# A change to a kernel

A Trainium2 kernel in Tile for eight cores. Each change is traced through the code before it is run; then its result is given, and at the end why.

## The inputs

From the reference program:

~~~python
D_MODEL = 2048
BATCH = 1
SEQ = 256
DEPTH = 1
CHUNK = 64
D_MIX = 2 * D_MODEL
SSD_WIDTH = D_MIX // 2
SBA_WIDTH = D_MIX - SSD_WIDTH
SSD_HEAD_DIM = 64
SSD_HEADS = SSD_WIDTH // SSD_HEAD_DIM
SSD_GROUPS = 4
SSD_STATE = 128
SSD_CONV = 4
SBA_HEAD_DIM = 128
SBA_HEADS = SBA_WIDTH // SBA_HEAD_DIM
Q_BLOCK = 128
EPS = 1e-6
CONV_DIM = SSD_WIDTH + 2 * SSD_GROUPS * SSD_STATE
IN_SPLITS = (
    SSD_WIDTH,
    SSD_WIDTH + CONV_DIM,
    SSD_WIDTH + CONV_DIM + SSD_HEADS,
    SSD_WIDTH + CONV_DIM + SSD_HEADS + SBA_WIDTH,
    SSD_WIDTH + CONV_DIM + SSD_HEADS + 2 * SBA_WIDTH,
    SSD_WIDTH + CONV_DIM + SSD_HEADS + 3 * SBA_WIDTH,
)
IN_COLS = SSD_WIDTH + CONV_DIM + SSD_HEADS + 4 * SBA_WIDTH
kernel_name = "hybrid_ssd_stickbreaking_parallel_heads"
_drawn_inputs = setup_float32
def setup_float32(seed: int = 0) -> dict:
    key = jax.random.key(0)
    ks = jax.random.split(key, 12)
    f32 = jnp.float32
    x = jax.random.normal(ks[0], (BATCH, SEQ, D_MODEL), f32)
    norm_w = 1.0 + 0.02 * jax.random.normal(ks[1], (DEPTH, D_MODEL), f32)
    w_in = jax.random.normal(ks[2], (DEPTH, D_MODEL, IN_COLS), f32) * D_MODEL ** -0.5
    conv_w = jax.random.normal(ks[3], (DEPTH, SSD_CONV, CONV_DIM), f32) * SSD_CONV ** -0.5
    conv_b = 0.02 * jax.random.normal(ks[4], (DEPTH, CONV_DIM), f32)
    dt0 = jnp.exp(jax.random.uniform(ks[5], (DEPTH, SSD_HEADS), f32,
                                     math.log(1e-3), math.log(1e-1)))
    dt_bias = dt0 + jnp.log(-jnp.expm1(-dt0))
    a_log = jnp.log(jax.random.uniform(ks[6], (DEPTH, SSD_HEADS), f32, 1.0, 16.0))
    d_skip = 1.0 + 0.02 * jax.random.normal(ks[7], (DEPTH, SSD_HEADS), f32)
    ssd_norm_w = 1.0 + 0.02 * jax.random.normal(ks[8], (DEPTH, SSD_WIDTH), f32)
    w_out = jax.random.normal(ks[9], (DEPTH, D_MIX, D_MODEL), f32) * D_MIX ** -0.5
    final_norm_w = 1.0 + 0.02 * jax.random.normal(ks[10], (D_MODEL,), f32)
    return {"x": x, "norm_w": norm_w, "w_in": w_in, "conv_w": conv_w, "conv_b": conv_b,
            "dt_bias": dt_bias, "a_log": a_log, "d_skip": d_skip, "ssd_norm_w": ssd_norm_w,
            "w_out": w_out, "final_norm_w": final_norm_w}
def setup_float32(seed=0):
    import zlib
    import numpy as np
    out = dict(_drawn_inputs(seed))
    spreads = {}
    factors = {'norm_w': 2.933,
     'conv_b': 10.174,
     'd_skip': 61.008,
     'ssd_norm_w': 21.825,
     'final_norm_w': 8.18}
    for name, (base, spread) in spreads.items():
        noise = np.random.default_rng([zlib.crc32(name.encode()), seed]).standard_normal(out[name].shape)
        drawn = base * np.exp(spread * noise) if base else spread * noise
        out[name] = __import__('jax').numpy.asarray(drawn.astype(out[name].dtype))
    for name, factor in factors.items():
        out[name] = (out[name] * factor).astype(out[name].dtype)
    return out
def setup_inputs():
    return {k: jnp.asarray(v).astype(jnp.bfloat16) for k, v in setup_float32(0).items()}
~~~

## The kernel

This version passes the check below.

~~~python
import concourse.bass as bass
import concourse.tile as tile
from concourse import mybir
from concourse.libnrt import PhysicalAddress, get_dma_mask_from_physical
from concourse.libnrt_rust import logical_to_physical_core_id
from contextlib import ExitStack
BF = mybir.dt.bfloat16
F32 = mybir.dt.float32
ACT = mybir.ActivationFunctionType
ALU = mybir.AluOpType
ENG = mybir.EngineType
ALL = [list(range(8))]
EPS = 1e-6
D = 2048
NEG = -1e30
O_Z, O_X, O_B, O_C, O_DT, O_Q, O_K, O_V, O_G = (
    0, 2048, 4096, 4608, 5120, 5152, 7200, 9248, 11296)
def input_shard_spec():
    return {}
def route(arm, src, dst):
    node, base = arm.pa.node_id, arm.logical - arm.logical % 8
    a, b = (logical_to_physical_core_id(base + r, node) for r in (src, dst))
    pa = PhysicalAddress.from_phys(b, node_id=node)
    return dict(pid=pa.pnc, routing_id=pa.rid, dma_engine_mask=get_dma_mask_from_physical(a, b))
def kernel(tc, ins, outs):
    nc = tc.nc
    x, w_in, w_out = ins["x"], ins["w_in"], ins["w_out"]
    out = outs[0]
    V, S, G, P = nc.vector, nc.scalar, nc.gpsimd, nc.tensor
    with ExitStack() as es:
        cst = es.enter_context(tc.tile_pool(name="cst", bufs=1))
        wp = es.enter_context(tc.tile_pool(name="wp", bufs=1))
        sb = es.enter_context(tc.tile_pool(name="sb", bufs=1))
        rot = es.enter_context(tc.tile_pool(name="rot", bufs=2))
        pmm = es.enter_context(tc.tile_pool(name="pmm", bufs=3, space=bass.MemoryType.PSUM))
        pat = es.enter_context(tc.tile_pool(name="pat", bufs=3, space=bass.MemoryType.PSUM))
        psm = es.enter_context(tc.tile_pool(name="psm", bufs=2, space=bass.MemoryType.PSUM))
        def MM(out, lhsT, rhs, start, stop):
            P.matmul(out=out, lhsT=lhsT, rhs=rhs, start=start, stop=stop, skip_group_check=True)
        since, gate = [], []
        def after(later, earlier):
            tc.add_manual_dep(later, earlier.name, mybir.DependencyInfo(mybir.DependencyClass.NoSync, mybir.DependencyReason.DATA), reason="table order")
        def act(**kw):
            ins = S.activation(**kw).ins
            if kw["func"] in (ACT.Tanh, ACT.Ln):
                for g in gate:
                    after(ins, g)
                since.append(ins)
        def table(name):
            load = S.preload_act_table_set(name).ins
            for ins in since:
                after(load, ins)
            since.clear()
            gate[:] = [load]
        ident = cst.tile([128, 128], BF, name="ident")
        G.memset(ident[:], 1.0)
        G.affine_select(out=ident[:], in_=ident[:], pattern=[[-1, 128]], compare_op=ALU.is_equal, fill=0.0, base=0, channel_multiplier=1)
        ones = cst.tile([128, 128], BF, name="ones")
        V.memset(ones[:], 1.0)
        epst = cst.tile([128, 1], F32, name="epst")
        V.memset(epst[:], EPS)
        table("natural_log_exp_and_others")
        half = cst.tile([1, 2, 128], BF, name="half")
        G.memset(half[:], 0.0)
        G.memset(half[:, 0, 0:64], 0.5)
        G.memset(half[:, 1, 64:128], 0.5)
        xt = [sb.tile([128, D], BF, name=f"x{i}") for i in range(2)]
        nwr = cst.tile([16, 128], BF, name="nwr")
        S.dma_start(out=nwr[:], in_=ins["norm_w"][0, :].rearrange("(k p) -> k p", p=128))
        for c in range(2):
            for i in range(2):
                nc.sync.dma_start(out=xt[i][:, 1024 * c:1024 * c + 1024], in_=x[0, i * 128:i * 128 + 128, 1024 * c:1024 * c + 1024])
        pall = cst.tile([6, 3072], BF, name="pall")
        hall = cst.tile([1, 96], BF, name="hall")
        G.dma_start(out=hall[:, 0:32], in_=ins["dt_bias"][:, :])
        G.dma_start(out=hall[:, 32:64], in_=ins["a_log"][:, :])
        G.dma_start(out=hall[:, 64:96], in_=ins["d_skip"][:, :])
        G.dma_start(out=pall[0:4, :], in_=ins["conv_w"][0])
        G.dma_start(out=pall[4:5, :], in_=ins["conv_b"][:, :])
        G.dma_start(out=pall[5:6, 0:2048], in_=ins["ssd_norm_w"][:, :])
        sqall = sb.tile([128, 8, 2], F32, name="sqall")
        bcx = sb.tile([128, 2, 256], BF, name="bcx")
        mall = [sb.tile([128, 8, 256], BF, name=f"mall{i}") for i in range(4)]
        fin = [sb.tile([128, 2048], BF, name=f"fin{i}") for i in range(2)]
        fsq = [sb.tile([128, 8], F32, name=f"fsq{i}") for i in range(2)]
        for t in fin + fsq:
            G.memset(t[:].bitcast(F32) if t in fin else t[:], 1.0)
        shared = [sqall, bcx, *mall, *fin, *fsq]
        cc = es.enter_context(tc.collective(replica_groups=ALL, shared_outs=[t[:] for t in shared], sems=10))
        pid = nc.partition_id()
        grp = pid // 2
        obc = (pid % 2) * 512 + grp * 128
        wr = w_in[0].rearrange("(k p) c -> p k c", p=128)
        def wload(name, base, n, width, pieces=1, t=None):
            t = wp.tile([128, 16, width], BF, name=name) if t is None else t
            q = 16 // pieces
            for p in range(pieces):
                nc.sync.dma_start(out=t[:, q * p:q * p + q, 0:width], in_=wr[:, q * p:q * p + q, bass.ds(n * width + base, width)])
            return t
        wx = wload("wx", O_X, pid, 256, 4)
        wq = wload("wq", O_Q, pid, 256, 2)
        wvd = wp.tile([128, 16, 260], BF, name="wvd")
        nc.sync.dma_start(out=wvd[:, :, 256:260], in_=wr[:, :, bass.ds(pid * 4 + O_DT, 4)])
        wload("wv", O_V, pid, 256, 2, wvd)
        wbc = wp.tile([128, 16, 128], BF, name="wbc")
        nc.sync.dma_start(out=wbc[:], in_=wr[:, :, bass.ds(obc + O_B, 128)])
        wz = wload("wz", O_Z, pid, 256, 2)
        wk = wload("wk", O_K, pid, 256, 2)
        hT = sb.tile([128, 16, 256], BF, name="hT")
        nw = cst.tile([128, 16], F32, name="nw")
        ss = sb.tile([128, 2, 2], F32, name="ss")
        rs = sb.tile([128, 2], F32, name="rs")
        junk = sb.tile([128, 1024], BF, name="junk")
        junk2 = sb.tile([128, 1024], BF, name="junk2")
        wm = pmm.tile([128, 512], F32, name="wm", tag="pmm")
        def spare(n):
            for _ in range(n):
                MM(wm[:, 0:128], ones[:], ones[:], True, True)
        v_sb = sb.tile([128, 2, 256], BF, name="v")
        dtr = sb.tile([128, 2, 4], F32, name="dtr")
        RB = sb.tile([128, 256], F32, name="RB")
        diag = sb.tile([128, 2, 2, 128], BF, name="diag")
        hrow = cst.tile([1, 12], BF, name="hrow")
        prow = cst.tile([6, 384], BF, name="prow")
        pp = cst.tile([128, 3, 8], F32, name="pp")
        hpar = cst.tile([128, 16], F32, name="hpar")
        aexp = cst.tile([128, 4], F32, name="aexp")
        def proj(w, c0, ps):
            for k in range(16):
                MM(ps, w[:, k, c0:c0 + 128], hT[:, k, :], k == 0, k == 15)
        def ptile(name):
            return pmm.tile([128, 512], F32, name=name, tag="pmm")
        def square(i, kk, eng):
            src = xt[i][:, kk * 1024:kk * 1024 + 1024]
            if eng is S:
                act(out=junk[:], in_=src, func=ACT.Square, accum_out=ss[:, i, kk:kk + 1])
            else:
                V.scalar_tensor_tensor(out=junk2[:], in0=src, scalar=1.0, in1=src, op0=ALU.mult, op1=ALU.mult, accum_out=ss[:, i, kk:kk + 1])
        def scaled(i, kk, tp, eng):
            if eng is S:
                for k in range(8):
                    act(out=hT[:, kk * 8 + k, i * 128:(i + 1) * 128], in_=tp[:, k, :], func=ACT.Identity, scale=nw[:, kk * 8 + k:kk * 8 + k + 1])
            else:
                V.tensor_tensor(out=hT[:, kk * 8:kk * 8 + 8, i * 128:(i + 1) * 128], in0=tp[:], in1=nw[:, kk * 8:kk * 8 + 8].unsqueeze(2).to_broadcast([128, 8, 128]), op=ALU.mult)
        xbc = sb.tile([128, 3, 256], BF, name="xbc")
        def taps_in(ps):
            ux = rot.tile([128, 256], F32, name="ux")
            V.tensor_tensor(out=ux[:], in0=ps[:, 0:256], in1=RB[:], op=ALU.mult)
            return ux
        def taps_bias(ux, n):
            acc = rot.tile([128, 256], F32, name="acc")
            act(out=acc[:], in_=ux[:], func=ACT.Identity, scale=pp[:, n, 3:4], bias=pp[:, n, 4:5])
            return acc
        def tap(acc, ux, n, j):
            sh = 3 - j
            V.scalar_tensor_tensor(out=acc[:, sh:256], in0=ux[:, 0:256 - sh], scalar=pp[:, n, j:j + 1], in1=acc[:, sh:256], op0=ALU.mult, op1=ALU.add)
        def conv(tiles):
            uxs = [taps_in(ps) for ps, _ in tiles]
            accs = [taps_bias(ux, n) for ux, (_, n) in zip(uxs, tiles)]
            for j in (2, 1, 0):
                for acc, ux, (_, n) in zip(accs, uxs, tiles):
                    tap(acc, ux, n, j)
            return accs
        def silu2(dst, src):
            t = rot.tile([128, 256], F32, name="t")
            act(out=t[:], in_=src, func=ACT.Tanh, scale=0.5)
            return V.scalar_tensor_tensor(out=dst, in0=t[:], scalar=1.0, in1=src, op0=ALU.add, op1=ALU.mult)
        def conv_silu(acc, n):
            return silu2(xbc[:, n, :], acc[:])
        dt_ = sb.tile([128, 2, 4], F32, name="dt_")
        dth = sb.tile([128, 2, 4], F32, name="dth")
        daw = sb.tile([128, 2, 2, 96], BF, name="daw")
        G.memset(daw[:], 0.0)
        def time_steps():
            dab = sb.tile([128, 2, 4], F32, name="dab")
            act(out=dab[:], in_=dtr[:], func=ACT.Abs)
            act(out=dab[:], in_=dab[:], func=ACT.Exp, scale=-1.0)
            act(out=dab[:], in_=dab[:], func=ACT.Ln, bias=1.0)
            V.scalar_tensor_tensor(out=dt_[:], in0=dtr[:], scalar=0.0, in1=dab[:], op0=ALU.max, op1=ALU.add)
            da = sb.tile([128, 2, 4], F32, name="da")
            V.scalar_tensor_tensor(out=da[:], in0=dt_[:], scalar=-1.0, in1=aexp[:].unsqueeze(1).to_broadcast([128, 2, 4]), op0=ALU.mult, op1=ALU.mult)
            for c in range(3):
                V.tensor_copy(out=daw[:, 0, :, 32 * c:32 * c + 4], in_=da[:])
            dlo = sb.tile([128, 2, 4], F32, name="dlo")
            V.tensor_tensor(out=dlo[:], in0=da[:], in1=daw[:, 0, :, 0:4], op=ALU.subtract)
            for c in range(3):
                V.tensor_copy(out=daw[:, 1, :, 32 * c:32 * c + 4], in_=dlo[:])
            V.tensor_scalar(out=dth[:], in0=dt_[:], scalar1=0.5, scalar2=None, op0=ALU.mult)
        class Proj:
            def __init__(self, name, w, c0):
                self.ps, self.w, self.c0, self.k = ptile(name), w, c0, 0
            def go(self, n=16):
                for k in range(self.k, min(16, self.k + n)):
                    MM(self.ps[:, 0:256], self.w[:, k, self.c0:self.c0 + 128], hT[:, k, :], k == 0, k == 15)
                self.k += n
                return self.ps
        qk = sb.tile([128, 2, 2, 256], BF, name="qk")
        def to_qk(ps, s_, n):
            V.scalar_tensor_tensor(out=qk[:, s_, n, :], in0=ps[:, 0:256], scalar=(128.0 ** -0.5 if s_ == 0 else 1.0), in1=RB[:], op0=ALU.mult, op1=ALU.mult)
        G.tensor_copy(out=hrow[:].rearrange("p (a h) -> p a h", a=3), in_=hall[:].rearrange("p (a h) -> p a h", a=3)[:, :, bass.ds(pid * 4, 4)])
        G.tensor_copy(out=prow[:, 0:256], in_=pall[:, bass.ds(pid * 256, 256)])
        G.tensor_copy(out=prow[0:5, 256:384], in_=pall[0:5, bass.ds(obc + 2048, 128)])
        none = cst.tile([128, 128], BF, name="none")
        G.memset(none[:], -1.0)
        U = cst.tile([128, 384], BF, name="U")
        G.memset(U[:], 1.0)
        G.affine_select(out=U[:, 0:256], in_=U[:, 0:256], pattern=[[1, 256]], compare_op=ALU.is_ge, fill=0.0, base=0, channel_multiplier=-1)
        G.affine_select(out=U[:, 256:384], in_=U[:, 256:384], pattern=[[1, 128]], compare_op=ALU.is_ge, fill=0.0, base=0, channel_multiplier=-1)
        Un = cst.tile([128, 128], BF, name="Un")
        G.memset(Un[:], -1.0)
        G.affine_select(out=Un[:], in_=Un[:], pattern=[[1, 128]], compare_op=ALU.is_ge, fill=0.0, base=0, channel_multiplier=-1)
        selh = cst.tile([96, 4, 128], BF, name="selh")
        G.memset(selh[:], 0.0)
        for c in range(3):
            G.affine_select(out=selh[:], in_=selh[:], pattern=[[-1, 4], [0, 128]], compare_op=ALU.not_equal, fill=1.0, base=-32 * c, channel_multiplier=1)
        xp = sb.tile([128, 2, 2, 2, 128], BF, name="xp")
        G.memset(xp[:], 0.0)
        msba = cst.tile([128, 128], BF, name="msba")
        G.memset(msba[:], 0.0)
        G.affine_select(out=msba[:], in_=msba[:], pattern=[[1, 128]], compare_op=ALU.is_gt, fill=NEG, base=0, channel_multiplier=-1)
        Lneg = cst.tile([128, 128], BF, name="Lneg")
        G.memset(Lneg[:], -1.0)
        G.affine_select(out=Lneg[:], in_=Lneg[:], pattern=[[-1, 128]], compare_op=ALU.is_ge, fill=0.0, base=0, channel_multiplier=1)
        xres = []
        for i in range(2):
            t = cst.tile([128, 256], BF, name=f"xres{i}")
            G.tensor_copy(out=t[:], in_=xt[i][:, bass.ds(pid * 256, 256)])
            xres.append(t)
        cut = sb.tile([96, 256], BF, name="cut")
        ncum = sb.tile([128, 8], F32, name="ncum")
        def running_sums():
            cup = psm.tile([96, 256], F32, name="cup", tag="psm")
            ncp = psm.tile([128, 8], F32, name="ncp", tag="psm")
            for u in range(2):
                MM(cup[:], daw[:, u, 0, :], U[:, 0:256], u == 0, False)
                MM(cup[:, 128:256], daw[:, u, 1, :], U[:, 0:128], False, u == 1)
            for u in range(2):
                MM(ncp[:, 0:4], Un[:], daw[:, u, 0, 0:4], u == 0, False)
                MM(ncp[:, 4:8], Un[:], daw[:, u, 1, 0:4], False, False)
                MM(ncp[:, 4:8], none[:], daw[:, u, 0, 0:4], False, u == 1)
            return cup, ncp
        def split_sums(cup, ncp):
            cur = sb.tile([96, 256], F32, name="cur")
            S.copy(out=cut[:], in_=cup[:])
            yield
            V.tensor_copy(out=ncum[:], in_=ncp[:])
            V.tensor_tensor(out=cur[:], in0=cup[:], in1=cut[:], op=ALU.subtract)
            S.copy(out=cut[32:64, :], in_=cur[32:64, :])
            S.copy(out=cut[64:96, :], in_=cur[64:96, :])
            yield
            V.tensor_tensor(out=cut[64:96, :], in0=cur[64:96, :], in1=cut[64:96, :], op=ALU.subtract)
        def x_token_major():
            for b in range(2):
                tp = psm.tile([128, 2, 128], BF, name="xtp", tag="psm")
                for n in range(2):
                    P.transpose(out=tp[:, n, :], in_=xbc[:, n, b * 128:(b + 1) * 128], identity=ident[:])
                for h in range(4):
                    pr, hh = h // 2, h % 2
                    act(out=xp[:, b, pr, hh, 64 * hh:64 * hh + 64], in_=tp[:, pr, 64 * hh:64 * hh + 64], func=ACT.Identity, scale=dth[:, b, h:h + 1])
        with tc.manual_schedule(engines={ENG.PE, ENG.Activation, ENG.DVE}):
            spare(21)
            pt = psm.tile([128, 64], BF, name="pt", tag="psm")
            P.transpose(out=pt[:, 0:16], in_=nwr[:], identity=ident[0:16, 0:16])
            V.tensor_copy(out=nw[:], in_=pt[:, 0:16])
            square(0, 0, S)
            square(1, 0, S)
            for kk in range(2):
                for i in range(2):
                    pool, tag = (pmm, "pmm") if i == kk == 1 else (pat, "pat")
                    tp = pool.tile([128, 8, 128], BF, name="tp", tag=tag)
                    for k in range(8):
                        P.transpose(out=tp[:, k, :], in_=xt[i][:, (kk * 8 + k) * 128:(kk * 8 + k + 1) * 128], identity=ident[:])
                    spare(2)
                    scaled(i, kk, tp, S if (kk, i) == (1, 0) else V)
            square(0, 1, S)
            square(1, 1, V)
            V.tensor_tensor(out=rs[:], in0=ss[:, :, 0], in1=ss[:, :, 1], op=ALU.add)
            act(out=rs[:], in_=rs[:], func=ACT.Ln, scale=1.0 / D, bias=epst[:])
            act(out=rs[:], in_=rs[:], func=ACT.Exp, scale=-0.5)
            px = [ptile("px") for _ in range(2)]
            for q in range(4):
                for n in range(2):
                    for k in range(4 * q, 4 * q + 4):
                        MM(px[n][:, 0:256], wx[:, k, 128 * n:128 * n + 128], hT[:, k, :], k == 0, k == 15)
            q0 = Proj("pq", wq, 0)
            q0.go(4)
            for i in range(2):
                V.tensor_scalar(out=diag[:, 0, i, :], in0=ident[:], scalar1=rs[:, i:i + 1], scalar2=None, op0=ALU.mult)
                V.scalar_tensor_tensor(out=diag[:, 1, i, :], in0=ident[:], scalar=rs[:, i:i + 1], in1=diag[:, 0, i, :], op0=ALU.mult, op1=ALU.subtract)
            pt2 = psm.tile([128, 3, 8], BF, name="pt2", tag="psm")
            for n in range(3):
                r = 6 if n < 2 else 5
                P.transpose(out=pt2[:, n, 0:r], in_=prow[0:r, 128 * n:128 * n + 128], identity=ident[0:r, 0:r])
            hp = pat.tile([128, 16], F32, name="hp", tag="pat")
            dsk = hrow[:, 8:12].rearrange("p (j h) -> p h j", h=2)
            MM(hp[:, 0:12], ones[0:1, :], hrow[:], True, False)
            MM(hp[:, 12:14], half[:, 0, :], dsk[:, 0, :], False, False)
            MM(hp[:, 12:14], half[:, 1, :], dsk[:, 1, :], False, True)
            V.tensor_copy(out=pp[:, :, 0:5], in_=pt2[:, :, 0:5])
            V.tensor_scalar(out=pp[:, 0:2, 5:6], in0=pt2[:, 0:2, 5:6], scalar1=0.5, scalar2=None, op0=ALU.mult)
            V.tensor_copy(out=hpar[:, 0:14], in_=hp[:, 0:14])
            rbp = psm.tile([128, 256], F32, name="rbp", tag="psm")
            for u in range(2):
                MM(rbp[:], ones[:], diag[:, u].rearrange("p i t -> p (i t)"), u == 0, u == 1)
            S.copy(out=RB[:], in_=rbp[:])
            act(out=aexp[:], in_=hpar[:, 4:8], func=ACT.Exp)
            accs = conv([(px[0], 0), (px[1], 1)])
            to_qk(q0.go(12), 0, 0)
            table("exp_and_others")
            for n in range(2):
                conv_silu(accs[n], n)
            table("natural_log_exp_and_others")
            to_qk(Proj("pq", wq, 128).go(16), 0, 1)
            pv = [pat.tile([128, 260], F32, name="pv", tag="pat") for _ in range(2)]
            for kk in range(2):
                for i in range(2):
                    for k in range(8 * kk, 8 * kk + 8):
                        MM(pv[i][:], hT[:, k, i * 128:(i + 1) * 128], wvd[:, k, :], k == 0, k == 15)
            for i in range(2):
                V.scalar_tensor_tensor(out=dtr[:, i, :], in0=pv[i][:, 256:260], scalar=rs[:, i:i + 1], in1=hpar[:, 0:4], op0=ALU.mult, op1=ALU.add)
            time_steps()
            table("exp_and_others")
            bc = Proj("pbc", wbc, 0)
            bc.go(16)
            z0 = Proj("pz", wz, 0)
            sums = running_sums()
            split = split_sums(*sums)
            z0.go(8)
            ux = taps_in(bc.ps)
            next(split)
            acc = taps_bias(ux, 2)
            next(split)
            tap(acc, ux, 2, 2)
            tap(acc, ux, 2, 1)
            for _ in split:
                pass
            tap(acc, ux, 2, 0)
            x_token_major()
            made = conv_silu(acc, 2).ins
        def gather(dst, src, sem):
            cc.remote_dma_broadcast_einops(dst[:], src, remote_sem=cc.sems[sem], repeat="R p f -> S p R f")
            cc.wait_inc(cc.sems[sem], 16, acquire=[dst[:]])
        def sigmoid(dst, src):
            V.tensor_scalar(out=src, in0=src, scalar1=-40.0, scalar2=None, op0=ALU.max)
            act(out=dst, in_=src, func=ACT.Exp, scale=-1.0)
            act(out=dst, in_=dst, func=ACT.Ln, bias=1.0)
            act(out=dst, in_=dst, func=ACT.Exp, scale=-1.0)
        decs = []
        def decay(h):
            sg = pat.tile([128, 256], F32, name="sg", tag="pat")
            MM(sg[:], selh[:, h, :], cut[:], True, True)
            seg = rot.tile([128, 2, 128], F32, name="seg")
            for b in range(2):
                V.tensor_scalar(out=seg[:, b, :], in0=sg[:, 128 * b:128 * b + 128], scalar1=ncum[:, 4 * b + h:4 * b + h + 1], scalar2=0.0, op0=ALU.add, op1=ALU.min)
            dec = sb.tile([128, 384], BF, name=f"dec{h}")
            act(out=dec[:, 128:256], in_=sg[:, 128:256], func=ACT.Exp, bias=ncum[:, h:h + 1])
            act(out=dec[:].rearrange("p (b c) -> p b c", b=3)[:, 0:3:2, :], in_=seg[:], func=ACT.Exp)
            decs.append(dec)
        cbm = sb.tile([128, 384], BF, name="cbm")
        ms = []
        def swap_bc():
            for arm in tc.SwitchCoreId([ENG.Pool]):
                rank = arm.logical % 8
                pair = [rank - rank % 2, rank - rank % 2 + 1]
                for r in pair:
                    cc.remote_dma(bcx[:, rank % 2, :], xbc[:, 2, :], remote_sem=cc.sems[7], **route(arm, rank, r))
                total = sum(route(arm, r, rank)["dma_engine_mask"].bit_count() for r in pair)
                cc.wait_inc(cc.sems[7], total, acquire=[bcx[:]])
        def c_times_b():
            cbp = psm.tile([128, 384], F32, name="cbp", tag="psm")
            MM(cbp[:, 0:256], bcx[:, 0, 0:128], bcx[:, 1, :], True, False)
            MM(cbp[:, 256:384], bcx[:, 0, 128:256], bcx[:, 1, 128:256], False, True)
            V.scalar_tensor_tensor(out=cbm[:], in0=cbp[:], scalar=0.25, in1=U[:], op0=ALU.mult, op1=ALU.mult)
            for h in range(4):
                dec = decs[h]
                m = sb.tile([128, 384], BF, name=f"m{h}")
                V.tensor_tensor(out=m[:], in0=dec[:], in1=cbm[:], op=ALU.mult)
                ms.append(m)
        yps, yts = [], []
        def ssd_out(h):
            pr, hh = h // 2, h % 2
            if hh == 0:
                yps.append(pat.tile([128, 256], F32, name="yp", tag="pat"))
            yp, m = yps[pr], ms[h]
            MM(yp[:], xp[:, 0, pr, hh, :], m[:, 0:256], hh == 0, False)
            MM(yp[:, 128:256], xp[:, 1, pr, hh, :], m[:, 256:384], False, hh == 1)
            if hh == 1:
                yt = sb.tile([128, 256], F32, name=f"yt{pr}")
                V.scalar_tensor_tensor(out=yt[:], in0=xbc[:, pr, :], scalar=hpar[:, 12 + pr:13 + pr], in1=yp[:], op0=ALU.mult, op1=ALU.add)
                yts.append(yt)
        zs, sphs, osb = [], [], []
        def scores(h):
            z = pat.tile([128, 384], F32, name="z", tag="pat")
            MM(z[:, 0:256], qk[:, 1, h, 0:128], qk[:, 0, h, :], True, False)
            MM(z[:, 256:384], qk[:, 1, h, 128:256], qk[:, 0, h, 128:256], False, False)
            MM(z[:, 0:128], ident[:], msba[:], False, False)
            MM(z[:, 256:384], ident[:], msba[:], False, False)
            zs.append(z)
            a = rot.tile([128, 384], F32, name="a")
            act(out=a[:], in_=z[:], func=ACT.Abs)
            act(out=a[:], in_=a[:], func=ACT.Exp, scale=-1.0)
            act(out=a[:], in_=a[:], func=ACT.Ln, bias=1.0)
            sp = rot.tile([128, 384], F32, name="sp")
            V.scalar_tensor_tensor(out=sp[:], in0=z[:], scalar=0.0, in1=a[:], op0=ALU.max, op1=ALU.add)
            sph = rot.tile([128, 2, 384], BF, name="sph")
            V.tensor_copy(out=sph[:, 0], in_=sp[:])
            V.tensor_tensor(out=sph[:, 1], in0=sp[:], in1=sph[:, 0], op=ALU.subtract)
            sphs.append(sph)
        wts = []
        def later_sums(h):
            z, sph = zs[h], sphs[h]
            for u in range(2):
                MM(z[:, 0:256], Lneg[:], sph[:, u, 0:256], False, False)
                MM(z[:, 128:256], none[:], sph[:, u, 256:384], False, False)
                MM(z[:, 256:384], Lneg[:], sph[:, u, 256:384], False, u == 1)
            wt = rot.tile([128, 384], BF, name="wt")
            act(out=wt[:], in_=z[:], func=ACT.Exp)
            wts.append(wt)
        def attend(h):
            o = psm.tile([128, 256], F32, name="o", tag="psm")
            MM(o[:], v_sb[:, 0, 128 * h:128 * h + 128], wts[h][:, 0:256], True, False)
            MM(o[:, 128:256], v_sb[:, 1, 128 * h:128 * h + 128], wts[h][:, 256:384], False, True)
            ob = sb.tile([128, 256], F32, name=f"osb{h}")
            V.tensor_copy(out=ob[:], in_=o[:])
            osb.append(ob)
        ysq = sb.tile([128, 2, 256], BF, name="ysq")
        mix = sb.tile([128, 4, 256], BF, name="mix")
        zgs, sent = [], []
        def zgate(ps):
            zt = rot.tile([128, 256], F32, name="zt")
            V.tensor_tensor(out=zt[:], in0=ps[:, 0:256], in1=RB[:], op=ALU.mult)
            zg = rot.tile([128, 256], F32, name="zg")
            silu2(zg[:], zt[:])
            zgs.append(zg)
        def ygate(pr):
            sent.append(V.scalar_tensor_tensor(out=mix[:, pr, :], in0=yts[pr][:], scalar=pp[:, pr, 5:6], in1=zgs[pr][:], op0=ALU.mult, op1=ALU.mult).ins)
            gather(mall[pr], mix[:, pr, :], 1 + pr)
            yg = rot.tile([128, 256], F32, name="yg")
            G.tensor_tensor(out=yg[:], in0=yts[pr][:], in1=zgs[pr][:], op=ALU.mult)
            act(out=ysq[:, pr, :], in_=yg[:], func=ACT.Square, scale=0.5)
        rb = sb.tile([128, 2, 4], F32, name="rb")
        sqc = sb.tile([128, 2], F32, name="sqc")
        def square_sums():
            sqp = psm.tile([128, 2], F32, name="sqp", tag="psm")
            for i in range(2):
                for pr in range(2):
                    MM(sqp[:, i:i + 1], ysq[:, pr, 128 * i:128 * i + 128], ones[:, 0:1], i == pr == 0, i == pr == 1)
            sent.append(V.tensor_copy(out=sqc[:], in_=sqp[:]).ins)
            gather(sqall, sqc[:], 0)
        def group_norm():
            V.tensor_reduce(out=rb[:], in_=sqall[:].rearrange("p (g c) i -> p i g c", c=2), axis=mybir.AxisListType.X, op=ALU.add)
            act(out=rb[:], in_=rb[:], func=ACT.Ln, scale=1.0 / 512, bias=epst[:])
            act(out=rb[:], in_=rb[:], func=ACT.Exp, scale=-0.5)
        def ggate(ps, n):
            gt = rot.tile([128, 256], F32, name="gt")
            V.tensor_tensor(out=gt[:], in0=ps[:, 0:256], in1=RB[:], op=ALU.mult)
            gs = rot.tile([128, 256], F32, name="gs")
            sigmoid(gs[:], gt[:])
            og = rot.tile([128, 256], F32, name="og")
            V.tensor_tensor(out=og[:], in0=osb[n][:], in1=gt[:], op=ALU.mult)
            V.tensor_tensor(out=mix[:, 2 + n, :], in0=og[:], in1=gs[:], op=ALU.mult)
            gather(mall[2 + n], mix[:, 2 + n, :], 3 + n)
        es.enter_context(tc.manual_schedule(engines={ENG.PE}))
        def late(load, first):
            tc.add_manual_dep(load.ins, first.name, mybir.DependencyInfo(mybir.DependencyClass.Sync, mybir.DependencyReason.DATA), reason="behind the exchange")
        wg = wp.tile([128, 16, 256], BF, name="wg")
        wo = wp.tile([128, 32, 256], BF, name="wo")
        fw = cst.tile([128, 256], BF, name="fw")
        wor = w_out[0].rearrange("(k p) c -> p k c", p=128)
        def load_wg(c):
            return nc.sync.dma_start(out=wg[:, 8 * c:8 * c + 8, :], in_=wr[:, 8 * c:8 * c + 8, bass.ds(pid * 256 + O_G, 256)])
        def load_wo(c):
            return nc.sync.dma_start(out=wo[:, 16 * c:16 * c + 16, :], in_=wor[:, 16 * c:16 * c + 16, bass.ds(pid * 256, 256)])
        load_wg(0)
        late(load_wg(1), made)
        late(load_wo(0), made)
        for i in range(2):
            act(out=v_sb[:, i, :], in_=pv[i][:, 0:256], func=ACT.Identity, scale=rs[:, i:i + 1])
        z0.go(8)
        swap_bc()
        zgate(z0.ps)
        z1 = Proj("pz", wz, 128)
        for h in range(4):
            decay(h)
            z1.go(4)
        zgate(z1.ps)
        table("natural_log_exp_and_others")
        c_times_b()
        k0 = Proj("pk", wk, 0)
        to_qk(k0.go(16), 1, 0)
        k1 = Proj("pk", wk, 128)
        k1.go(4)
        ssd_out(0)
        ssd_out(1)
        ygate(0)
        k1.go(4)
        scores(0)
        k1.go(4)
        ssd_out(2)
        ssd_out(3)
        ygate(1)
        to_qk(k1.go(4), 1, 1)
        g0 = Proj("pg", wg, 0)
        g0.go(8)
        scores(1)
        g0.go(8)
        square_sums()
        late(load_wo(1), sent[2])
        late(nc.sync.dma_start(out=fw[:], in_=ins["final_norm_w"][bass.ds(pid * 256, 256)].unsqueeze(0).to_broadcast([128, 256])), sent[2])
        later_sums(0)
        g1 = Proj("pg", wg, 128)
        g1.go(6)
        attend(0)
        ggate(g0.ps, 0)
        group_norm()
        g1.go(4)
        later_sums(1)
        g1.go(6)
        attend(1)
        ggate(g1.ps, 1)
        po = [ptile("po") for _ in range(2)]
        part = [sb.tile([128, 256], F32, name=f"part{i}") for i in range(2)]
        psum = [sb.tile([128, 256], BF, name=f"psum{i}") for i in range(2)]
        def ssd_group(g):
            pool, tag = (pat, "pat") if g < 3 else (psm, "psm")
            ps = pool.tile([128, 2, 256], F32, name="psg", tag=tag)
            for i in range(2):
                for j in range(4):
                    r, n = 2 * g + j // 2, j % 2
                    MM(ps[:, i, :], mall[n][:, r, i * 128:(i + 1) * 128], wo[:, 2 * r + n, :], i == j == 0, i == 1 and j == 3)
            for i in range(2):
                dst = psum[i] if g == 3 else part[i]
                src = part[i] if g else xres[i]
                V.scalar_tensor_tensor(out=dst[:], in0=ps[:, i, :], scalar=rb[:, i, g:g + 1], in1=src[:], op0=ALU.mult, op1=ALU.add)
        def outproj(i, n):
            for r in range(8):
                MM(po[i][:, 0:256], mall[n][:, r, i * 128:(i + 1) * 128], wo[:, 14 + 2 * r + n, :], n == 2 and r == 0, n == 3 and r == 7)
        fos = []
        def weigh(i):
            fo = sb.tile([128, 256], BF, name=f"fo{i}")
            fq = sb.tile([128, 1], F32, name=f"fq{i}")
            hq = rot.tile([128, 256], BF, name="hq")
            act(out=hq[:], in_=po[i][:, 0:256], func=ACT.Square, accum_out=fq[:])
            V.tensor_tensor(out=fo[:], in0=po[i][:, 0:256], in1=fw[:], op=ALU.mult)
            fos.append((fo, fq))
        def to_rank0(i):
            fo, fq = fos[i]
            for arm in tc.SwitchCoreId([ENG.Pool]):
                rank = arm.logical % 8
                cc.remote_dma(fsq[i][:, rank:rank + 1], fq[:], remote_sem=cc.sems[8 + i], **route(arm, rank, 0))
                cc.remote_dma(fin[i][:, 256 * rank:256 * rank + 256], fo[:], remote_sem=cc.sems[5 + i], **route(arm, rank, 0))
                if rank == 0:
                    total = sum(route(arm, r, 0)["dma_engine_mask"].bit_count() for r in range(8))
                    cc.wait_inc(cc.sems[8 + i], total, acquire=[fsq[i][:]])
                    cc.wait_inc(cc.sems[5 + i], total, acquire=[fin[i][:]])
        tots = []
        def statistic(i):
            tot = sb.tile([128, 1], F32, name=f"tot{i}")
            V.tensor_reduce(out=tot[:], in_=fsq[i][:], axis=mybir.AxisListType.X, op=ALU.add)
            act(out=tot[:], in_=tot[:], func=ACT.Ln, scale=1.0 / D, bias=epst[:])
            act(out=tot[:], in_=tot[:], func=ACT.Exp, scale=-0.5)
            tots.append(tot)
        def store(i):
            tot = tots[i]
            for c0, c1, c2 in ((0, 768, 768), (768, 1536, 2048)):
                ob = sb.tile([128, c2 - c0], BF, name=f"ob{i}{c0}")
                V.tensor_scalar(out=ob[:, 0:c1 - c0], in0=fin[i][:, c0:c1], scalar1=tot[:], scalar2=None, op0=ALU.mult)
                if c2 > c1:
                    act(out=ob[:, c1 - c0:c2 - c0], in_=fin[i][:, c1:c2], func=ACT.Identity, scale=tot[:])
                nc.sync.dma_start(out=out[0, i * 128:(i + 1) * 128, c0:c2], in_=ob[:])
        for g in range(4):
            ssd_group(g)
        es.enter_context(tc.manual_schedule(engines={ENG.PE, ENG.Activation, ENG.DVE}))
        for i in range(2):
            outproj(i, 2)
            MM(po[i][:, 0:256], ident[:], psum[i][:], False, False)
            outproj(i, 3)
            if i == 0:
                weigh(0)
        to_rank0(0)
        statistic(0)
        weigh(1)
        to_rank0(1)
        store(0)
        statistic(1)
        store(1)
~~~

## The check

Each version is built for the chip and then run in the instruction-level simulator with its race detector on. The run must end, and the outputs must be finite and agree with the reference within bounds. A version can fail by a data race, a semaphore race, a deadlock, NaN or inf, wrong values, a read of memory that it has not written, or a refusal by the build. The simulator fills memory that was never written with NaN and refuses most reads of bytes that still belong to an earlier tile. Tile gives a tile its slot at its first write; tiles of one tag take their slots in the order in which the code first writes them, while other ready work may be reordered; a deadlock over slots is found when the kernel is built. The race detector takes semaphore waits and drains, with what follows from them, as order. Queue order serves between TensorE's matmuls and transposes, except in the row-tile case below; on another engine it does not order a compute instruction's write after an earlier compute instruction's read, whatever the distance. It also counts as data races, when nothing orders them, two engines on one PSUM bank and 32-partition quadrant, reads included; two matmuls from different row tiles of one tiling mode into one bank and quadrant; and two Pool instructions in which different Q7 cores both read or both write the same 16 partitions, the cores being counted from each operand's start partition. A wait on an engine's compute instruction covers its earlier compute instructions. Most reads of SBUF or PSUM bytes last written under another tensor's name are refused, padding included.

## Change 1, to the kernel above

~~~diff
--- before.py
+++ after.py
@@ -46,6 +46,7 @@
                 for g in gate:
                     after(ins, g)
                 since.append(ins)
+            return ins
         def table(name):
             load = S.preload_act_table_set(name).ins
             for ins in since:
@@ -297,7 +298,7 @@
             MM(hp[:, 12:14], half[:, 0, :], dsk[:, 0, :], False, False)
             MM(hp[:, 12:14], half[:, 1, :], dsk[:, 1, :], False, True)
             V.tensor_copy(out=pp[:, :, 0:5], in_=pt2[:, :, 0:5])
-            V.tensor_scalar(out=pp[:, 0:2, 5:6], in0=pt2[:, 0:2, 5:6], scalar1=0.5, scalar2=None, op0=ALU.mult)
+            V.tensor_scalar(out=pp[:, 0:2, 5:6], in0=pt2[:, 0:2, 5:6], scalar1=0.5 * 512.0 ** 0.5, scalar2=None, op0=ALU.mult)
             V.tensor_copy(out=hpar[:, 0:14], in_=hp[:, 0:14])
             rbp = psm.tile([128, 256], F32, name="rbp", tag="psm")
             for u in range(2):
@@ -340,11 +341,6 @@
         def gather(dst, src, sem):
             cc.remote_dma_broadcast_einops(dst[:], src, remote_sem=cc.sems[sem], repeat="R p f -> S p R f")
             cc.wait_inc(cc.sems[sem], 16, acquire=[dst[:]])
-        def sigmoid(dst, src):
-            V.tensor_scalar(out=src, in0=src, scalar1=-40.0, scalar2=None, op0=ALU.max)
-            act(out=dst, in_=src, func=ACT.Exp, scale=-1.0)
-            act(out=dst, in_=dst, func=ACT.Ln, bias=1.0)
-            act(out=dst, in_=dst, func=ACT.Exp, scale=-1.0)
         decs = []
         def decay(h):
             sg = pat.tile([128, 256], F32, name="sg", tag="pat")
@@ -388,7 +384,7 @@
                 yt = sb.tile([128, 256], F32, name=f"yt{pr}")
                 V.scalar_tensor_tensor(out=yt[:], in0=xbc[:, pr, :], scalar=hpar[:, 12 + pr:13 + pr], in1=yp[:], op0=ALU.mult, op1=ALU.add)
                 yts.append(yt)
-        zs, sphs, osb = [], [], []
+        zs, sphs, os_ = [], [], []
         def scores(h):
             z = pat.tile([128, 384], F32, name="z", tag="pat")
             MM(z[:, 0:256], qk[:, 1, h, 0:128], qk[:, 0, h, :], True, False)
@@ -414,15 +410,13 @@
                 MM(z[:, 128:256], none[:], sph[:, u, 256:384], False, False)
                 MM(z[:, 256:384], Lneg[:], sph[:, u, 256:384], False, u == 1)
             wt = rot.tile([128, 384], BF, name="wt")
-            act(out=wt[:], in_=z[:], func=ACT.Exp)
+            since.append(act(out=wt[:], in_=z[:], func=ACT.Exp))
             wts.append(wt)
         def attend(h):
             o = psm.tile([128, 256], F32, name="o", tag="psm")
             MM(o[:], v_sb[:, 0, 128 * h:128 * h + 128], wts[h][:, 0:256], True, False)
             MM(o[:, 128:256], v_sb[:, 1, 128 * h:128 * h + 128], wts[h][:, 256:384], False, True)
-            ob = sb.tile([128, 256], F32, name=f"osb{h}")
-            V.tensor_copy(out=ob[:], in_=o[:])
-            osb.append(ob)
+            os_.append(o)
         ysq = sb.tile([128, 2, 256], BF, name="ysq")
         mix = sb.tile([128, 4, 256], BF, name="mix")
         zgs, sent = [], []
@@ -448,32 +442,33 @@
             sent.append(V.tensor_copy(out=sqc[:], in_=sqp[:]).ins)
             gather(sqall, sqc[:], 0)
         def group_norm():
-            V.tensor_reduce(out=rb[:], in_=sqall[:].rearrange("p (g c) i -> p i g c", c=2), axis=mybir.AxisListType.X, op=ALU.add)
-            act(out=rb[:], in_=rb[:], func=ACT.Ln, scale=1.0 / 512, bias=epst[:])
-            act(out=rb[:], in_=rb[:], func=ACT.Exp, scale=-0.5)
+            pairs = sqall[:].rearrange("p (g c) i -> p c i g", c=2)
+            G.tensor_tensor(out=rb[:], in0=pairs[:, 0], in1=pairs[:, 1], op=ALU.add)
+            G.tensor_scalar(out=rb[:], in0=rb[:], scalar1=512 * EPS, scalar2=-0.5, op0=ALU.add, op1=ALU.pow)
         def ggate(ps, n):
             gt = rot.tile([128, 256], F32, name="gt")
             V.tensor_tensor(out=gt[:], in0=ps[:, 0:256], in1=RB[:], op=ALU.mult)
-            gs = rot.tile([128, 256], F32, name="gs")
-            sigmoid(gs[:], gt[:])
+            th = rot.tile([128, 256], F32, name="th")
+            act(out=th[:], in_=gt[:], func=ACT.Tanh, scale=0.5)
             og = rot.tile([128, 256], F32, name="og")
-            V.tensor_tensor(out=og[:], in0=osb[n][:], in1=gt[:], op=ALU.mult)
-            V.tensor_tensor(out=mix[:, 2 + n, :], in0=og[:], in1=gs[:], op=ALU.mult)
+            V.scalar_tensor_tensor(out=og[:], in0=os_[n][:], scalar=0.5, in1=gt[:], op0=ALU.mult, op1=ALU.mult)
+            V.scalar_tensor_tensor(out=mix[:, 2 + n, :], in0=th[:], scalar=1.0, in1=og[:], op0=ALU.add, op1=ALU.mult)
             gather(mall[2 + n], mix[:, 2 + n, :], 3 + n)
         es.enter_context(tc.manual_schedule(engines={ENG.PE}))
         def late(load, first):
             tc.add_manual_dep(load.ins, first.name, mybir.DependencyInfo(mybir.DependencyClass.Sync, mybir.DependencyReason.DATA), reason="behind the exchange")
         wg = wp.tile([128, 16, 256], BF, name="wg")
         wo = wp.tile([128, 32, 256], BF, name="wo")
-        fw = cst.tile([128, 256], BF, name="fw")
+        fwb = cst.tile([128, 256], BF, name="fwb")
+        fw = cst.tile([128, 256], F32, name="fw")
         wor = w_out[0].rearrange("(k p) c -> p k c", p=128)
         def load_wg(c):
             return nc.sync.dma_start(out=wg[:, 8 * c:8 * c + 8, :], in_=wr[:, 8 * c:8 * c + 8, bass.ds(pid * 256 + O_G, 256)])
-        def load_wo(c):
-            return nc.sync.dma_start(out=wo[:, 16 * c:16 * c + 16, :], in_=wor[:, 16 * c:16 * c + 16, bass.ds(pid * 256, 256)])
+        def load_wo(k0, k1):
+            return nc.sync.dma_start(out=wo[:, k0:k1, :], in_=wor[:, k0:k1, bass.ds(pid * 256, 256)])
         load_wg(0)
         late(load_wg(1), made)
-        late(load_wo(0), made)
+        late(load_wo(0, 16), made)
         for i in range(2):
             act(out=v_sb[:, i, :], in_=pv[i][:, 0:256], func=ACT.Identity, scale=rs[:, i:i + 1])
         z0.go(8)
@@ -499,15 +494,17 @@
         ssd_out(2)
         ssd_out(3)
         ygate(1)
+        late(load_wo(16, 24), sent[1])
         to_qk(k1.go(4), 1, 1)
         g0 = Proj("pg", wg, 0)
         g0.go(8)
         scores(1)
         g0.go(8)
         square_sums()
-        late(load_wo(1), sent[2])
-        late(nc.sync.dma_start(out=fw[:], in_=ins["final_norm_w"][bass.ds(pid * 256, 256)].unsqueeze(0).to_broadcast([128, 256])), sent[2])
+        late(load_wo(24, 32), sent[2])
+        late(nc.sync.dma_start(out=fwb[:], in_=ins["final_norm_w"][bass.ds(pid * 256, 256)].unsqueeze(0).to_broadcast([128, 256])), sent[2])
         later_sums(0)
+        table("exp_and_others")
         g1 = Proj("pg", wg, 128)
         g1.go(6)
         attend(0)
@@ -519,6 +516,7 @@
         attend(1)
         ggate(g1.ps, 1)
         po = [ptile("po") for _ in range(2)]
+        G.tensor_scalar(out=fw[:], in0=fwb[:], scalar1=float(D) ** 0.5, scalar2=None, op0=ALU.mult)
         part = [sb.tile([128, 256], F32, name=f"part{i}") for i in range(2)]
         psum = [sb.tile([128, 256], BF, name=f"psum{i}") for i in range(2)]
         def ssd_group(g):
@@ -557,8 +555,7 @@
         def statistic(i):
             tot = sb.tile([128, 1], F32, name=f"tot{i}")
             V.tensor_reduce(out=tot[:], in_=fsq[i][:], axis=mybir.AxisListType.X, op=ALU.add)
-            act(out=tot[:], in_=tot[:], func=ACT.Ln, scale=1.0 / D, bias=epst[:])
-            act(out=tot[:], in_=tot[:], func=ACT.Exp, scale=-0.5)
+            G.tensor_scalar(out=tot[:], in0=tot[:], scalar1=D * EPS, scalar2=-0.5, op0=ALU.add, op1=ALU.pow)
             tots.append(tot)
         def store(i):
             tot = tots[i]
~~~

### Trace

1. Hunks in order.
- `act` returns `ins`.
- `pp[:, 0:2, 5:6]` is scaled by `0.5 * 512.0 ** 0.5`.
- `sigmoid` is removed.
- `osb` becomes `os_`, which holds PSUM tiles `o` (tag `psm`, two slots); the copy to SBUF goes.
- `since.append` now records the Exp that writes `wt`.
- `group_norm` becomes two Pool instructions on `sqall` and `rb`.
- `ggate` uses Tanh with tags `gt`, `th`, `og`.
- `fw` is split into `fwb` (BF) and `fw` (F32).
- `load_wo` takes bounds; a third load hangs on `sent[1]`.
- `table("exp_and_others")` is added after `later_sums(0)`.
- A Pool multiply makes `fw`.
- `statistic` finishes on Pool.

2. `act` and the tables. Can an ACTIVATE run under a set without its function? The last loaded set before the new call is `natural_log_exp_and_others`. The Ln users after it are `scores(0)` and `scores(1)`, both traced before `table("exp_and_others")`, so both Ln instructions are in `since` and the load follows them. The Lns of `group_norm` and `statistic` are gone. The two Tanhs of `ggate` are traced after the call and take `gate`, the new load. The `zgate` Tanhs were traced before the natural-log load and remain ahead of it. Exp is free to fall on either side: the Trainium skill's ScalarE page lists exp as the anchor of one set and as a member of the other, and tanh in `exp_and_others`. Square, Identity and Abs already run under both sets in the printed order.

3. Does the recorded `wt` Exp make a cycle? The load waits for `wt` of head 0, which needs `later_sums(0)` on PE, which needs `sph` of head 0. None of these needs a Tanh behind the load. Head 1's Exp is appended after the load and no later table call uses it. No cycle closes.

4. Scale of the group norm. The old factor was (s/512 + eps)^-0.5. The new one is (s + 512·eps)^-0.5, smaller by sqrt(512), about 22.63. Column 5 of `pp` is read only in `ygate`, for `mix[:, pr, :]`, and is now larger by the same 22.63. `ysq` comes from `yg`, which does not use column 5, so the statistic is unchanged. In `ssd_group` the product `ps * rb` is unchanged, and neither `xres` nor the attention half carries the factor. The values agree.

5. `group_norm` indices. `sqall` is [128, 8, 2]; "p (g c) i -> p c i g" with c=2 gives [128, 2, 2, 4]. `pairs[:, 0]` is [128, 2, 4], and element (i, g) is rank 2g, token block i; `pairs[:, 1]` is rank 2g+1. For g=0 ranks 0 and 1 are added, for g=3 ranks 6 and 7. `rb` is [128, 2, 4] and is read as `rb[:, i, g:g + 1]`. All operands are SBUF fp32, legal for Pool. `sqall` is acquired by `cc.wait_inc(cc.sems[0], 16, ...)` ahead of the read.

6. Pool pair hazards. The second instruction reads and writes `rb`, written by the first. The Trainium skill's GPSIMD page warns that one core may read what another wrote in the preceding instruction. Here every operand starts at partition 0 and spans 128, so core k touches only 16k to 16k+15 in both, and Tile tracks the dependency through `rb`. The base of the power is a sum of squares plus 5.12e-4, so it is positive; no NaN arises. Whether Pool takes `ALU.pow` the Trainium skill does not say; nothing printed forbids it, so a residual build risk stays.

7. `ggate` arithmetic. Formerly o·gt·sigmoid(gt). Now og = 0.5·o·gt and mix = (tanh(gt/2) + 1)·og, the same value since sigmoid(g) = (1 + tanh(g/2))/2. The clamp at -40 guarded the Exp; tanh saturates, so it is not needed. `os_[n]` is the only PSUM tensor input of its VectorE instruction, and `gt` is SBUF.

8. Does holding `o` close a slot cycle in `psm`? First writes run `cbp`, `sqp`, `o` of head 0, `o` of head 1, `psg` with g=3. With slots 0 and 1: `cbp` 0, `sqp` 1, `o0` 0, `o1` 1, `psg` whichever frees first. `o0` needs `cbp` read by the `cbm` product; `o1` needs `sqp` copied to `sqc`. `psg` needs the multiply making `og` for head 0 (or 1), which needs `g0.ps`, finished before `attend(0)` on PE. Nothing that releases `o0` waits on PE work behind `psg`. `o0`, `o1` and the `pat` and `pmm` tiles lie in different banks, so the DVE read does not meet a PE write; slot reuse is ordered by release.

9. `rot` tags. `gt`, `th` and `og` have two slots for two calls; `th` replaces `gs`. SBUF falls: two `osb` tiles (2 KiB) leave, `fw` grows by 1 KiB in all. No space question.

10. Loads of `wo`. `sent` has two entries after `ygate(1)`, so `sent[1]` exists; `sent[2]` exists after `square_sums`. Ranges 0:16, 16:24, 24:32 cover 32. `ssd_group` reads 2r+n, 0 to 15; `outproj` reads 14+2r+n, from 16 (r=0, n=2) to 31 (r=7, n=3). All are written.

11. `fw`. `fwb` is written by the DMA in full, the Pool multiply writes [128, 256] of `fw`, and `weigh` reads it later through Tile's dependency. The factor sqrt(2048) matches `tot` = (s + 2048·eps)^-0.5. `fq` comes from `po`, without `fw`. The final product is unchanged, and `fin` in bf16 has range to spare.

12. The tail, with Pool now inside `statistic`. Could rank 0 lock up? Its Pool sends for i=0, then waits for all ranks; the others only send. DVE order is `weigh(0)`, reduce 0, `weigh(1)`, `store(0)`, reduce 1. Reduce 0 needs the arrival for i=0 and the Pool power needs reduce 0. `to_rank0(1)` needs `weigh(1)`, which is ahead of anything that reads `tot` on both DVE and ACT. Whether Pool takes the power for i=0 before or after `to_rank0(1)`, no cycle forms. Other ranks hold 1.0 in `fsq`, or values never stored to their peers; finite either way. `tot` is written by DVE and rewritten in place by Pool; `store` follows the Pool write.

13. Cross-core order. The Pool power for `rb` sits behind the sem 0 wait, whose sends precede it on every core alike. Semaphore numbers and counts are untouched.

14. Weighing: the scales cancel, table order is tied, slots turn over. The riskiest new access is the late DVE read of `o` in `psm`, closed by the release of `o0` depending only on earlier PE work (step 8). The remaining doubt is the builder's acceptance of `pow` on Pool. The forecast is a pass.

Verdict before the run: it passes the check (chance of passing: 83 in 100).

### Result

The version was refused by the build.

~~~text
AssertionError: tensor_scalar on nc.gpsimd: op0=add and op1=pow must each be one of bypass, add, subtract, mult, max, min, is_equal, is_gt, is_ge, is_le, is_lt, the Pool engine's TENSOR_SCALAR op set (neuron-cc: NCC_IXCG966 "Instruction engine check failed (Pool)"; a bit-vector op pair is a Vector-engine-only form there, NCC_IBIR766). not_equal and the bit-vector ops run on nc.vector.tensor_scalar; divide, pow, mod and abs_max on neither engine's tensor_scalar
~~~

## Trying a fix

Steps 6 and 14 left this doubt open: `nc.gpsimd.tensor_scalar` refuses `op1=pow`, in `group_norm` and likewise in `statistic`, and VectorE's form lacks it too. Ln and Exp must supply the roots, under a natural-log set loaded after the last `ggate` Tanh, with the folded scales kept.

~~~diff
--- before.py
+++ after.py
@@ -445,5 +445,7 @@
             pairs = sqall[:].rearrange("p (g c) i -> p c i g", c=2)
             G.tensor_tensor(out=rb[:], in0=pairs[:, 0], in1=pairs[:, 1], op=ALU.add)
-            G.tensor_scalar(out=rb[:], in0=rb[:], scalar1=512 * EPS, scalar2=-0.5, op0=ALU.add, op1=ALU.pow)
+            G.tensor_scalar(out=rb[:], in0=rb[:], scalar1=512 * EPS, scalar2=None, op0=ALU.add)
+            act(out=rb[:], in_=rb[:], func=ACT.Ln)
+            act(out=rb[:], in_=rb[:], func=ACT.Exp, scale=-0.5)
         def ggate(ps, n):
             gt = rot.tile([128, 256], F32, name="gt")
@@ -510,5 +512,4 @@
         attend(0)
         ggate(g0.ps, 0)
-        group_norm()
         g1.go(4)
         later_sums(1)
@@ -516,4 +517,6 @@
         attend(1)
         ggate(g1.ps, 1)
+        table("natural_log_exp_and_others")
+        group_norm()
         po = [ptile("po") for _ in range(2)]
         G.tensor_scalar(out=fw[:], in0=fwb[:], scalar1=float(D) ** 0.5, scalar2=None, op0=ALU.mult)
@@ -556,5 +559,7 @@
             tot = sb.tile([128, 1], F32, name=f"tot{i}")
             V.tensor_reduce(out=tot[:], in_=fsq[i][:], axis=mybir.AxisListType.X, op=ALU.add)
-            G.tensor_scalar(out=tot[:], in0=tot[:], scalar1=D * EPS, scalar2=-0.5, op0=ALU.add, op1=ALU.pow)
+            V.tensor_scalar(out=tot[:], in0=tot[:], scalar1=D * EPS, scalar2=None, op0=ALU.add)
+            act(out=tot[:], in_=tot[:], func=ACT.Ln)
+            act(out=tot[:], in_=tot[:], func=ACT.Exp, scale=-0.5)
             tots.append(tot)
         def store(i):
~~~

No `pow` remains, and exp(-0.5·ln(s + n·eps)) keeps both folded scales. The new load follows both `ggate` Tanhs through `since`, and all three later Lns follow it through `gate`. `rb` is first needed in `ssd_group(0)`, after the moved call. The tail's ACT order is that of the passing kernel. Remaining risks are the Pool add on a permuted view of `sqall` and a fault the build refusal hid, such as the late PSUM read of `o`; both look small. Chance of passing: 85 in 100.

The patched version passed the check.

The run confirms that the build accepts the patched forms and that this order of table loads passes; the patched version was not run on a chip. It is a cure: no `pow` is left in `group_norm` or `statistic`, and the folded scales, the Tanh gates and the direct read of `o` stay. It gives up the roots free of Ln and Exp, adds a table load and moves `group_norm()` behind head 1's gate. "Ln and Exp must supply the roots" is too strong: the message bars `pow` from `tensor_scalar` only.

## Why change 1 failed

What decides is the op list of one instruction form on one engine, and it comes from the message: both ops of a fused Pool `tensor_scalar` have to be in the list, so the legal `add` does not carry the other one. Before the change, the Ln and Exp ACTIVATEs of both statistics kept these lines clear of the rule.

On a chip. The build refuses this version, so no program exists and nothing reaches a chip.

The trace in hindsight. Step 6 went wrong. It wrote "nothing printed forbids it, so a residual build risk stays." It reached the exact operand and then let the absence of a rule close the step, and step 14 kept it only as a doubt. Step 12 met the second call and tested its order only. Step 5's "legal for Pool" is true of memory and dtype, but it does not speak of the op.

Step 12 also says that rank 0's Pool "waits for all ranks", which is not so: in this kernel `cc.wait_inc`, called on `cc.sems` without `block_collective=True`, runs nothing and holds no engine, and it is the later reads of `fsq` and `fin` that wait. Its finding of no cycle does not suffer from this.

The printed code offered a warning, not the rule: every Pool compute call in the passing kernel is a memset, copy, `affine_select` or multiply, and no `pow` appears on any engine, so both calls were the first use of that op.

The account of the scales in steps 4 and 11 is right, and the patched version keeps those factors. Step 8's slots also stand. Step 2's reasoning on the load after `later_sums(0)` stands too.

One remark in step 2 is false: in the printed order Square and Abs are traced under `natural_log_exp_and_others` only, and of the three functions it names only Identity is traced under both sets. Change 1 puts the Square of `weigh` under `exp_and_others`; the patched version traces it under the natural-log set again.

To carry over. When a change moves arithmetic to Pool as a `tensor_scalar`, check each of `op0` and `op1` against the set that this engine's instruction accepts; `pow` is in neither Pool's nor VectorE's `tensor_scalar`.
